# A change to a kernel

A Trainium2 kernel in Tile. Each change is traced through the code before it is run; then its result is given, and at the end why.

## The inputs

From the reference program:

~~~python
D_MODEL = 2048
BATCH = 1
SEQ = 256
DEPTH = 1
GDN_HEADS = 8
GDN_DK = 128
GDN_DV = 128
GDN_CONV = 4
GDN_CHUNK = 64
FOX_HEADS = 8
FOX_DH = 128
FOX_BLOCK = 128
MEM_LEN = 256
MEM_HEADS = 4
MEM_DH = 256
D_FF = 4 * D_MODEL
N_BRANCH = 3
EPS = 1e-6
GDN_QK = GDN_HEADS * GDN_DK
GDN_V = GDN_HEADS * GDN_DV
GDN_QKV = 2 * GDN_QK + GDN_V
FOX_W = FOX_HEADS * FOX_DH
MEM_W = MEM_HEADS * MEM_DH
IN_SPLITS = (GDN_QKV, GDN_V, GDN_HEADS, GDN_HEADS, FOX_W, FOX_W, FOX_W, FOX_HEADS, MEM_W, N_BRANCH * D_MODEL)
D_IN = 2 * GDN_QK + 2 * GDN_V + 2 * GDN_HEADS + 3 * FOX_W + FOX_HEADS + MEM_W + N_BRANCH * D_MODEL
kernel_name = "hybrid_gdn_fox_memory_block"
_drawn_inputs = setup_inputs
def setup_inputs(seed: int = 0) -> dict:
    key = jax.random.key(seed)
    ks = jax.random.split(key, 24)
    L, D = DEPTH, D_MODEL
    nrm = lambda k, shape, fan_in: jax.random.normal(k, shape, jnp.float32) * (fan_in ** -0.5)
    gain = lambda k, shape: 1.0 + 0.02 * jax.random.normal(k, shape, jnp.float32)
    a_log = jnp.log(jax.random.uniform(ks[5], (L, GDN_HEADS), jnp.float32, 1.0, 16.0))
    dt = jnp.exp(jax.random.uniform(ks[6], (L, GDN_HEADS), jnp.float32, np.log(1e-3), np.log(1e-1)))
    dt_bias = dt + jnp.log(-jnp.expm1(-dt))
    return {
        "x": jax.random.normal(ks[0], (BATCH, SEQ, D), jnp.float32),
        "mem": jax.random.normal(ks[1], (BATCH, MEM_LEN, D), jnp.float32),
        "g_mix": gain(ks[2], (L, D)),
        "w_in": nrm(ks[3], (L, D, D_IN), D),
        "conv_w": nrm(ks[4], (L, GDN_CONV, GDN_QKV), GDN_CONV),
        "a_log": a_log,
        "dt_bias": dt_bias,
        "gdn_norm_g": gain(ks[7], (L, GDN_DV)),
        "fox_b_f": jax.random.uniform(ks[8], (L, FOX_HEADS), jnp.float32, 1.0, 4.0),
        "fox_q_norm": gain(ks[9], (L, FOX_DH)),
        "fox_k_norm": gain(ks[10], (L, FOX_DH)),
        "g_mem": gain(ks[11], (L, D)),
        "w_mem_kv": nrm(ks[12], (L, D, 2 * MEM_W), D),
        "mem_q_norm": gain(ks[13], (L, MEM_DH)),
        "mem_k_norm": gain(ks[14], (L, MEM_DH)),
        "w_up_gdn": nrm(ks[15], (L, GDN_V, D), GDN_V),
        "w_up_fox": nrm(ks[16], (L, FOX_W, D), FOX_W),
        "w_up_mem": nrm(ks[17], (L, MEM_W, D), MEM_W),
        "w_out": nrm(ks[18], (L, D, D), D),
        "g_mlp": gain(ks[19], (L, D)),
        "w_ff1": nrm(ks[20], (L, D, D_FF), D),
        "w_ff2": nrm(ks[21], (L, D_FF, D), D_FF),
    }
def setup_inputs(seed=0):
    import zlib
    import numpy as np
    out = dict(_drawn_inputs(seed))
    spreads = {}
    factors = {'g_mix': 4.197,
     'gdn_norm_g': 8.0,
     'fox_q_norm': 8.0,
     'fox_k_norm': 8.0,
     'g_mem': 8.0,
     'mem_q_norm': 8.0,
     'mem_k_norm': 8.0,
     'g_mlp': 3.354}
    for name, (base, spread) in spreads.items():
        noise = np.random.default_rng([zlib.crc32(name.encode()), seed]).standard_normal(out[name].shape)
        drawn = base * np.exp(spread * noise) if base else spread * noise
        out[name] = __import__('jax').numpy.asarray(drawn.astype(out[name].dtype))
    for name, factor in factors.items():
        out[name] = (out[name] * factor).astype(out[name].dtype)
    return out
~~~

## The kernel

This version passes the check below.

~~~python
from contextlib import ExitStack
import numpy as np
import concourse.bass as bass
import concourse.tile as tile
from concourse import mybir
from concourse._compat import with_exitstack
F32 = mybir.dt.float32
F32R = mybir.dt.float32r
AF = mybir.ActivationFunctionType
ALU = mybir.AluOpType
AX = mybir.AxisListType
P = 128
D = 2048
S = 256
KT = D // P
H = 8
DFF = 4 * D
EPS = 1e-6
NEG = -1e30
C_GX, C_GM, C_GL, C_CONV = 0, 16, 32, 48
C_GDN, C_FQ, C_FK, C_MQ, C_MK, C_BIAS, C_ALOG = 144, 145, 146, 147, 149, 151, 152
NPK = 153
K_ID, K_ONE, K_GMASK, K_FMASK, K_M32, K_TBD, K_PBD, K_EV, K_OD, K_RST = (
    0, 128, 256, 640, 1024, 1152, 1156, 1160, 1161, 1162)
NCST = K_RST + 256
N4, N2, NT = 22, 7, 4
NWF, NHI, NLO = 4, 5, 5
XB = 3
PRI = 100
@with_exitstack
def body(ctx: ExitStack, tc: tile.TileContext, I, out, dbg=None):
    nc = tc.nc
    cp = ctx.enter_context(tc.tile_pool(name="cp", bufs=1))
    wp = ctx.enter_context(tc.tile_pool(name="wp", bufs=3))
    s4 = ctx.enter_context(tc.tile_pool(name="s4", bufs=N4))
    s2p = ctx.enter_context(tc.tile_pool(name="s2p", bufs=N2))
    tp = ctx.enter_context(tc.tile_pool(name="tp", bufs=2))
    sp = ctx.enter_context(tc.tile_pool(name="sp", bufs=1))
    pacc = ctx.enter_context(tc.tile_pool(name="pacc", bufs=4, space=bass.MemoryType.PSUM))
    psm = ctx.enter_context(tc.tile_pool(name="psm", bufs=4, space=bass.MemoryType.PSUM))
    dr = ctx.enter_context(tc.tile_pool(name="dr", bufs=1, space=bass.MemoryType.DRAM))
    cnt = [0]
    def nm(s):
        cnt[0] += 1
        return f"{s}{cnt[0]}"
    def t4(name, shape=(P, 4, 256), dt=F32):
        return s4.tile(list(shape), dt, tag="s4", name=nm(name))
    def t2(name, shape=(P, 2, 256), dt=F32):
        return s2p.tile(list(shape), dt, tag="s2", name=nm(name))
    class Blocks:
        def __init__(self, name, n=8, dt=F32):
            self.t = [t4(name, dt=dt) for _ in range(n // 4)]
        def __getitem__(self, k):
            if isinstance(k, slice):
                return self.t[k.start // 4][:, k.start % 4:k.start % 4 + k.stop - k.start, :]
            return self.t[k // 4][:, k % 4, :]
    class Split:
        def __init__(self, name, n=8):
            self.h, self.l = Blocks(name + "h", n, F32R), Blocks(name + "l", n, F32R)
        def __call__(self, k):
            return self.h[k], self.l[k]
    class Pairs:
        def __init__(self, name, n):
            self.t = [t4(name, (P, 2, 2, 256), F32R) for _ in range(n // 2)]
        def __call__(self, k):
            t = self.t[k // 2]
            return t[:, k % 2, 0, :], t[:, k % 2, 1, :]
        def both(self, k):
            return self.t[k // 2][:, k % 2].rearrange("p a t -> p (a t)")
    def sm():
        return psm.tile([P, 512], F32, tag="sm", name=nm("sm"))
    def acc():
        return pacc.tile([P, 512], F32, tag="acc", name=nm("acc"))
    def tap(name, ap):
        if dbg is not None and name in dbg:
            nc.sync.dma_start(dbg[name], ap)
    mm = nc.tensor.matmul
    V, A, G = nc.vector, nc.scalar, nc.gpsimd
    pk = cp.tile([P, NPK], F32, name="pk")
    cst = cp.tile([P, NCST], F32, name="cst")
    nc.sync.dma_start(pk, I["pk"])
    ident = cst[:, K_ID:K_ID + 128]
    ones = cst[:, K_ONE:K_ONE + 128]
    pwt = cp.tile([P, 4], F32, name="pwt")
    for i, e in enumerate((-0.5, 0.5, -1.0)):
        G.memset(pwt[:, i:i + 1], e)
    def power(o, a, e):
        i = {-0.5: 0, 0.5: 1, -1.0: 2}[e]
        q = o.shape[0]
        n = o.shape[1]
        G.tensor_tensor(o, a, pwt[:q, i:i + 1].to_broadcast([q, n]), ALU.pow)
    bg = []
    def spawn(gen):
        bg.append(gen)
        return gen
    def spawn_now(gen):
        next(spawn(gen))
    def tick():
        for g in list(bg):
            if next(g, 0) == 0:
                bg.remove(g)
    def finish(gen):
        while gen in bg:
            if next(gen, 0) == 0:
                bg.remove(gen)
    def wtile(n=2048):
        return wp.tile([P, n], F32, tag="wf", name=nm("wf"), bufs=NWF)
    def split_half(w, i):
        n = w.shape[1] // 2
        c = w[:, i * n:i * n + n]
        hi = wp.tile([P, n], F32R, tag="whi", name=nm("whi"), bufs=NHI)
        lo = wp.tile([P, n], F32R, tag="wlo", name=nm("wlo"), bufs=NLO)
        A.copy(hi, c)
        V.tensor_tensor(lo, c, hi.bitcast(F32), ALU.subtract)
        return hi, lo
    def weights(src, ahead=PRI):
        with tc.high_priority(ahead):
            w = wtile(src.shape[1])
            nc.sync.dma_start(w, src)
            return [split_half(w, i) for i in range(2)]
    def gemm_a(srcs, act, evac, first=None, final=False):
        ps = [acc(), acc()]
        nk = len(srcs) * 4
        for c, src in enumerate(srcs):
            parts = weights(src) if first is None else first[c]
            order = [(k4, tb) for k4 in range(4) for tb in range(2)]
            if final and c == len(srcs) - 1:
                order.sort(key=lambda o: o[1])
            for k4, tb in order:
                k = c * 4 + k4
                xh, xl = act(k)
                wh, wl = (t[:, k4 % 2 * 512:k4 % 2 * 512 + 512] for t in parts[k4 // 2])
                t = slice(tb * 128, tb * 128 + 128)
                mm(ps[tb], xh[:, t], wh, start=(k == 0), stop=False)
                mm(ps[tb], xh[:, t], wl, start=False, stop=False)
                mm(ps[tb], xl[:, t], wh, start=False, stop=(k == nk - 1))
                if final and k == nk - 1:
                    evac(tb, ps[tb])
            tick()
        for tb in range(2):
            if not final:
                with tc.high_priority(PRI + 50):
                    evac(tb, ps[tb])
    def mm3(o, wh, wl, xh, xl, first, last):
        mm(o, wh, xh, start=first, stop=False)
        mm(o, wl, xh, start=False, stop=False)
        mm(o, wh, xl, start=False, stop=last)
    def gemm_b(srcs, act, dst):
        t = t2("lo")
        for f, src in enumerate(srcs):
            ps = acc()
            parts = weights(src)
            for k in range(KT):
                wh, wl = (t_[:, k % 8 * 128:k % 8 * 128 + 128] for t_ in parts[k // 8])
                ops = [(ps, wh, act.both(k)), (ps[:, 0:256], wl, act(k)[0])]
                if k == KT - 1:
                    ops.reverse()
                for i, (o, w, x) in enumerate(ops):
                    mm(o, w, x, start=(k == 0 and i == 0), stop=(k == KT - 1 and i == 1))
            tick()
            A.copy(t[:, f, :], ps[:, 256:512])
            V.tensor_tensor(dst[:, f, :], ps[:, 0:256], t[:, f, :], ALU.add)
    def gemm_b2(srcs, act, dst):
        t = t2("lo")
        ps = [acc(), acc()]
        with tc.high_priority(PRI):
            w = [wtile(src.shape[1]) for src in srcs]
            for w_, src in zip(w, srcs):
                nc.sync.dma_start(w_, src)
            halves = [[split_half(w_, i) for w_ in w] for i in range(2)]
        for k in range(KT):
            ops = []
            for f in range(2):
                wh, wl = (t_[:, k % 8 * 128:k % 8 * 128 + 128] for t_ in halves[k // 8][f])
                ops.append((f, ps[f], wh, act.both(k)))
                ops.append((f, ps[f][:, 0:256], wl, act(k)[0]))
            ops = ops[0::2] + ops[1::2] if k < KT - 1 else ops[1::2] + ops[0::2]
            for i, (f, o, w_, x) in enumerate(ops):
                mm(o, w_, x, start=(k == 0 and i < 2), stop=(k == KT - 1 and i >= 2))
            if k % 8 == 7:
                tick()
        for f in range(2):
            A.copy(t[:, f, :], ps[f][:, 256:512])
            V.tensor_tensor(dst[:, f, :], ps[f][:, 0:256], t[:, f, :], ALU.add)
    def turned(src, n=4):
        a = s2p.tile([P, 4, n, 32], F32, tag="turn", name=nm("ta"), bufs=NT)
        V.transpose(a, src.rearrange("p (c i b) -> p b c i", b=4, i=32))
        d = dr.tile([P, 4, n * 32], F32, tag=f"turn{n}", bufs=4, name=nm("turn"))
        nc.sync.dma_start(d, a.rearrange("p b c r -> p b (c r)"))
        b = s2p.tile([P, 4, n * 32], F32, tag="turn", name=nm("tb"), bufs=NT)
        nc.sync.dma_start(b, d.rearrange("(a q) b x -> (q b) a x", a=4))
        return b.rearrange("p a (c r) -> p c a r", c=n)
    def in_32(ap):
        return ap.rearrange("p c (a r) -> p c a r", a=4)
    def load_T(src, q):
        xt = t4("xt")
        nc.sync.dma_start(xt, src[:, q * 4:q * 4 + 4, :])
        return xt
    def split_scaled(dst, xt, q, gcol, rows=None, ks=range(4)):
        for k in ks:
            g = pk[:, gcol + q * 4 + k:gcol + q * 4 + k + 1]
            h, l = dst(q * 4 + k)
            if rows is None:
                A.activation(h, xt[:, k, :], AF.Copy, scale=g)
                V.scalar_tensor_tensor(l, xt[:, k, :], g, h.bitcast(F32), ALU.mult, ALU.subtract)
            else:
                V.scalar_tensor_tensor(xt[:, k, :], xt[:, k, :], g, rows, ALU.mult, ALU.mult)
                A.copy(h, xt[:, k, :])
                V.tensor_tensor(l, xt[:, k, :], h.bitcast(F32), ALU.subtract)
    def row_stats(name, src):
        ss = sp.tile([P, 2, 2], F32, name=nm(name))
        for tb in range(2):
            for i in range(2):
                xt = t4("xs", (P, 1024))
                nc.sync.dma_start(xt, src[tb][:, i * 1024:i * 1024 + 1024])
                A.activation(xt, xt, AF.Square, accum_out=ss[:, tb, i:i + 1])
            yield 1
        st = sp.tile([P, 2], F32, name=nm(name))
        V.tensor_reduce(st, ss, AX.X, ALU.add)
        V.tensor_scalar(st, st, 1.0 / D, EPS, ALU.mult, ALU.add)
        power(rstd[name], st, -0.5)
        yield 1
    rstd = {n: sp.tile([P, 2], F32, name="rstd_" + n) for n in ("m", "x")}
    rstd_m, rstd_x = rstd["m"], rstd["x"]
    rbc = cp.tile([P, 256], F32, name="rbc")
    mact, hact = Split("m", 16), Pairs("h", 16)
    xt0, w0 = t4("xt"), wtile()
    first = [[]]
    for i in range(2):
        nc.sync.dma_start(xt0[:, 2 * i:2 * i + 2, :], I["memT"][:, 2 * i:2 * i + 2, :])
        nc.sync.dma_start(w0[:, i * 1024:i * 1024 + 1024], I["w_kv"][0, 0][:, i * 1024:i * 1024 + 1024])
    for i in range(2):
        split_scaled(mact, xt0, 0, C_GM, ks=(2 * i, 2 * i + 1))
        first[0].append(split_half(w0, i))
    for q in range(1, 4):
        split_scaled(mact, load_T(I["memT"], q), q, C_GM)
        first.append(weights(I["w_kv"][0, q], 0))
    def prep_x():
        nc.sync.dma_start(cst, I["cst"])
        yield 1
        for _ in row_stats("m", I["mem"]):
            yield 1
        for _ in row_stats("x", I["x"]):
            yield 1
        pr = sm()
        for tb in range(2):
            dg = tp.tile([P, 128], F32, tag="dg", name=nm("dg"), bufs=1)
            V.tensor_scalar(dg, ident, rstd_x[:, tb:tb + 1], None, ALU.mult)
            mm(pr[:, tb * 128:tb * 128 + 128], ones, dg, start=True, stop=True)
        A.copy(rbc, pr[:, :256])
        yield 1
        for q in range(4):
            xt = load_T(I["xT"], q)
            for i in range(2):
                split_scaled(hact, xt, q, C_GX, rbc, ks=(2 * i, 2 * i + 1))
                yield 1
    gq = cp.tile([P, 3], F32, name="gq")
    V.tensor_scalar(gq[:, 0:1], pk[:, C_FQ:C_FQ + 1], 128 ** -0.5, None, ALU.mult)
    V.tensor_scalar(gq[:, 1:3], pk[:, C_MQ:C_MQ + 2], 256 ** -0.5, None, ALU.mult)
    def head_scale(ps, rs, nh, dh, f2):
        sc = {} if rs is None else {"scale": rs}
        f = tp.tile([P, 4], F32, tag="hnf", name=nm("hnf"), bufs=4)
        sq = t2("sq", (P, 512))
        if nh == 2:
            for h in range(2):
                A.activation(sq[:, h * dh:h * dh + dh], ps[:, h * dh:h * dh + dh], AF.Square, **sc,
                             accum_out=f[:, h:h + 1])
        else:
            A.activation(sq, ps, AF.Square, **sc)
            V.tensor_reduce(f[:, :nh], sq.rearrange("p (h d) -> p h d", h=nh), AX.X, ALU.add)
        V.tensor_scalar(f[:, :nh], f[:, :nh], 1.0 / dh, EPS, ALU.mult, ALU.add)
        power(f2, f[:, :nh], -0.5)
        if rs is not None:
            V.tensor_scalar(f2, f2, rs, None, ALU.mult)
    def heads_T(n, dst, tb, gains):
        pt = turned(n)
        yield 1
        yield 1
        ng = len(gains)
        for gi, g in enumerate(gains):
            A.activation(in_32(dst[:, gi:4:ng, tb * 128:tb * 128 + 128]), pt[:, gi:4:ng], AF.Copy, scale=g)
    def key_T(ps, rs, nh, dh, dst, tb, gains):
        f2 = tp.tile([P, 4], F32, tag="hnf2", name=nm("hnf2"), bufs=4)[:, :nh]
        head_scale(ps, rs, nh, dh, f2)
        n = t2("hn", (P, 512))
        V.tensor_tensor(n.rearrange("p (h d) -> p h d", h=nh), ps.rearrange("p (h d) -> p h d", h=nh),
                        f2.unsqueeze(2).to_broadcast([P, nh, dh]), ALU.mult)
        yield 1
        yield from heads_T(n, dst, tb, gains)
    def query_T(ps, rs, nh, dh, dst, tb, gains, f2):
        head_scale(ps, rs, nh, dh, f2)
        yield from heads_T(ps, dst, tb, gains)
    def split(o_h, o_l, ps):
        A.copy(o_h, ps)
        V.tensor_tensor(o_l, ps, o_h.bitcast(F32), ALU.subtract)
    kTm = [t4("kTm") for _ in range(2)]
    vm = [t4("vm", (P, 2, 512)) for _ in range(2)]
    bg_prep = spawn(prep_x())
    for g in range(2):
        def ev(tb, ps, g=g):
            spawn_now(key_T(ps, rstd_m[:, tb:tb + 1], 2, 256, kTm[g], tb,
                            [pk[:, C_MK + i:C_MK + i + 1] for i in range(2)]))
        gemm_a([I["w_kv"][g, c] for c in range(4)], mact, ev, first if g == 0 else None)
    for g in range(2):
        def ev(tb, ps, g=g):
            A.activation(vm[g][:, tb, :], ps, AF.Copy, scale=rstd_m[:, tb:tb + 1])
        gemm_a([I["w_kv"][2 + g, c] for c in range(4)], mact, ev)
    finish(bg_prep)
    qTm = [t4("qTm") for _ in range(2)]
    fqm = sp.tile([P, 2, 4], F32, name="fqm")
    oM = Split("oM")
    def mem_attn(h):
        pl = sm()
        for tb in range(2):
            for d in range(2):
                c = h % 2 * 2 + d
                mm(pl[:, tb * 256:tb * 256 + 256], qTm[h // 2][:, c, tb * 128:tb * 128 + 128],
                   kTm[h // 2][:, c, :], start=(d == 0), stop=(d == 1))
        L = t2("Lm", (P, 2, 2, 128))
        small = lambda n: tp.tile([P, 2], F32, tag=n, name=nm(n))
        mx, sv, rs = small("mmx"), small("msv"), small("mrs")
        V.tensor_reduce(mx, pl.rearrange("p (b k) -> p b k", b=2), AX.X, ALU.max, negate=True)
        V.tensor_tensor(mx, mx, fqm[:, :, h], ALU.mult)
        for tb in range(2):
            c = slice(tb * 256, tb * 256 + 256)
            A.activation(L[:, :, tb, :], pl[:, c].rearrange("p (b k) -> p b k", b=2), AF.Exp,
                         bias=mx[:, tb:tb + 1], scale=fqm[:, tb, h:h + 1], accum_out=sv[:, tb:tb + 1])
        V.reciprocal(rs, sv)
        for tb in range(2):
            V.tensor_scalar(L[:, :, tb, :], L[:, :, tb, :], rs[:, tb:tb + 1], None, ALU.mult)
        yield 1
        pt = turned(L.rearrange("p b c k -> p (b c k)"))
        yield 1
        yield 1
        pT = t2("pTm", (P, 512))
        A.copy(in_32(pT.rearrange("p (c t) -> p c t", c=4)), pt)
        yield 1
        po = sm()
        for d in range(2):
            for kb in range(2):
                w = h % 2 * 256 + d * 128
                mm(po[:, d * 256:d * 256 + 256], vm[h // 2][:, kb, w:w + 128],
                   pT[:, kb * 256:kb * 256 + 256], start=(kb == 0), stop=(kb == 1))
        split(oM.h[2 * h:2 * h + 2], oM.l[2 * h:2 * h + 2], po.rearrange("p (a t) -> p a t", a=2))
    def mem_heads():
        for h in range(4):
            for _ in mem_attn(h):
                yield 1
            yield 1
    NR = 96
    E = []
    colb = sp.tile([P, 2, 8], F32, name="colb")
    colc = sp.tile([P, 2, 8], F32, name="colc")
    colt = sp.tile([P, 8, 6], F32, name="colt")
    d_row = dr.tile([16, 256], F32, name="d_row")
    def head_scalars():
        pssm = sm()
        wsm = weights(I["w_small"])
        for k in range(KT):
            wh, wl = (t[:, k % 8 * NR:k % 8 * NR + NR] for t in wsm[k // 8])
            mm3(pssm[:NR, :256], wh, wl, *hact(k), k == 0, k == KT - 1)
        rows = [t4("rows", (NR, 4, 256)) for _ in range(2)]
        t_, e_, u_, w_ = (rows[0][:, i, :] for i in range(4))
        r_, mn, bc = (rows[1][:, i, :] for i in range(3))
        beta, cum = bc[0:32], bc
        V.memset(bc[32:64], 0.0)
        V.tensor_scalar(t_, pssm[:NR, :256], pk[:NR, C_BIAS:C_BIAS + 1], None, ALU.add)
        A.activation(e_, t_, AF.Abs)
        A.activation(e_, e_, AF.Exp, scale=-1.0)
        V.tensor_scalar(u_, e_, 1.0, None, ALU.add)
        V.reciprocal(r_, u_)
        V.scalar_tensor_tensor(w_, u_, -1.0, e_, ALU.add, ALU.subtract)
        V.tensor_tensor(w_, w_, r_, ALU.mult)
        A.activation(e_, u_, AF.Ln)
        V.tensor_tensor(w_, e_, w_, ALU.subtract)
        V.tensor_scalar(mn, t_, 0.0, None, ALU.min)
        A.activation(beta, mn[0:32, :], AF.Exp)
        V.tensor_tensor(beta, beta, r_[0:32, :], ALU.mult)
        V.tensor_tensor(mn[64:96, :], mn[64:96, :], w_[64:96, :], ALU.subtract)
        V.tensor_tensor_scan(cum[64:96, :], ones[64:96, 0:1].to_broadcast([32, 256]), mn[64:96, :], 0.0,
                             ALU.mult, ALU.add)
        ea = sp.tile([64, 1], F32, name="ea")
        A.activation(ea[32:64, :], pk[32:64, C_ALOG:C_ALOG + 1], AF.Exp)
        V.tensor_scalar(t_[32:64, :], t_[32:64, :], 0.0, None, ALU.max)
        V.tensor_tensor(w_[32:64, :], w_[32:64, :], t_[32:64, :], ALU.add)
        V.tensor_scalar(w_[32:64, :], w_[32:64, :], ea[32:64, :], -1.0, ALU.mult, ALU.mult)
        gam = t2("gam", (64, 4, 64))
        gam_f = gam.rearrange("p c t -> p (c t)")
        V.tensor_tensor_scan(gam_f[32:64, :], cst[32:64, K_RST:K_RST + 256], w_[32:64, :], 0.0, ALU.mult, ALU.add)
        yield 1
        g_ = gam[32:64]
        gt = sp.tile([64, 4, 1], F32, name="gt")
        V.tensor_copy(gt[32:64], gam[32:64, :, 63:64])
        ct = t4("ct", (64, 4, 4, 64))
        V.memset(ct[32:64], 0.0)
        for c in range(4):
            V.tensor_scalar(ct[32:64, c, c, :], g_[:, c, :], -1.0, None, ALU.mult)
            if c < 3:
                V.tensor_scalar(ct[32:64, c + 1, c, :], g_[:, c, :], -1.0, gt[32:64, c, :], ALU.mult, ALU.add)
        for d in (2, 3):
            for c in range(4 - d):
                V.tensor_scalar(ct[32:64, c + d, c, :], ct[32:64, c + d - 1, c, :], gt[32:64, c + d - 1, :], None,
                                ALU.add)
        ct_f = ct.rearrange("p a c t -> p a (c t)")
        nc.sync.dma_start(d_row[0:8, :], gam_f[32:40, :])
        nc.sync.dma_start(d_row[8:16, :], cum[64:72, :])
        yield 1
        pcol, pct = sm(), sm()
        for tb in range(2):
            nc.tensor.transpose(pcol[:, tb * NR:tb * NR + NR], bc[:, tb * 128:tb * 128 + 128], ident[0:NR, 0:NR])
        for i, (tb, c) in enumerate(((0, 0), (0, 1), (0, 2), (0, 3), (1, 2), (1, 3))):
            nc.tensor.transpose(pct[:, i * 8:i * 8 + 8], ct_f[32:40, c, tb * 128:tb * 128 + 128],
                                ident[32:40, 32:40])
        pc2 = pcol[:, 0:2 * NR].rearrange("p (b r) -> p b r", b=2)
        V.tensor_copy(colb, pc2[:, :, 0:8])
        V.tensor_copy(colc, pc2[:, :, 64:72])
        V.tensor_copy(colt.rearrange("p h s -> p s h"), pct[:, 0:48].rearrange("p (s h) -> p s h", s=6))
    def decay(hf):
        mk = cst[:, K_GMASK:K_GMASK + 384]
        gb = t4("gb")
        nc.sync.dma_start(gb, d_row[hf * 4:hf * 4 + 4, :].partition_broadcast(P))
        e = (t4("Ea", (P, 4, 4, 64)), t2("Eb", (P, 4, 2, 64)))
        yield 1
        for b, (s0, s1) in enumerate(((0, 4), (4, 6))):
            n = (s1 - s0) * 64
            V.tensor_tensor(e[b].rearrange("p h s t -> p h (s t)"), gb[:, :, 256 - n:256],
                            mk[:, s0 * 64:s1 * 64].unsqueeze(1).to_broadcast([P, 4, n]), ALU.add)
            V.tensor_tensor(e[b], e[b], colt[:, hf * 4:hf * 4 + 4, s0:s1].unsqueeze(3).to_broadcast(
                [P, 4, s1 - s0, 64]), ALU.add)
            yield 1
        for b in range(2):
            A.activation(e[b], e[b], AF.Exp)
        E.append([t.rearrange("p h s t -> p h (s t)") for t in e])
    oA = []
    o_tok = [None, None]
    zt = []
    def conv_pair(xp, ft0, dst, then):
        y = t2("cy")
        for f in range(2):
            cw = lambda i: pk[:, C_CONV + (ft0 + f) * 4 + i:C_CONV + (ft0 + f) * 4 + i + 1]
            A.activation(y[:, f, :], xp[:, f, 1:257], AF.Copy, scale=cw(0))
            for i in range(1, 4):
                V.scalar_tensor_tensor(y[:, f, :], xp[:, f, 1 + i:257 + i], cw(i), y[:, f, :], ALU.mult, ALU.add)
        yield 1
        A.activation(dst, y, AF.Silu)
        for _ in then():
            yield 1
    def gdn_gemm(hf):
        kT, qT = t4("kT"), t4("qT")
        vt = t4("vt", (P, 2, 4, 128))
        sums = tp.tile([P, 2, 2, 4], F32, tag="sums", name=nm("sums"))
        nk = tp.tile([P, 2, 4], F32, tag="nk", name=nm("nk"))
        sc = tp.tile([P, 2, 4], F32, tag="sc", name=nm("sc"))
        rq = tp.tile([P, 2, 4], F32, tag="rq", name=nm("rq"))
        flat = lambda t: t.rearrange("p b h -> p (b h)")
        st = dict(kT=kT, qT=qT, vt=vt, rq=rq, sc=sc)
        def squares(w, pr_):
            def then():
                d = (kT, qT)[w][:, pr_ * 2:pr_ * 2 + 2, :]
                sq = t2("ksq")
                A.activation(sq, d, AF.Square)
                yield 1
                pss = sm()
                for f in range(2):
                    for tb in range(2):
                        mm(pss[:, tb * 2 + f:tb * 2 + f + 1], sq[:, f, tb * 128:tb * 128 + 128], ones[:, 0:1],
                           start=True, stop=True)
                V.tensor_scalar(sums[:, w, :, pr_ * 2:pr_ * 2 + 2],
                                pss[:, 0:4].rearrange("p (b f) -> p b f", b=2), EPS, None, ALU.add)
                if pr_ == 1 and w == 0:
                    power(flat(nk), flat(sums[:, 0]), 0.5)
                    power(flat(sc), flat(sums[:, 0]), -1.0)
                    V.tensor_tensor(sc, sc, colb[:, :, hf * 4:hf * 4 + 4], ALU.mult)
                if pr_ == 1 and w == 1:
                    power(flat(rq), flat(sums[:, 1]), -0.5)
                    V.tensor_scalar(rq, rq, 128 ** -0.5, None, ALU.mult)
            return then
        def values(vT, pr_):
            def then():
                pv = turned(vT.rearrange("p f t -> p (f t)"))
                yield 1
                yield 1
                for f in range(2):
                    for tb in range(2):
                        h = pr_ * 2 + f
                        V.tensor_scalar(vt[:, tb, h, :].rearrange("p (a r) -> p a r", a=4), pv[:, f * 2 + tb],
                                        nk[:, tb, h:h + 1], None, ALU.mult)
            return then
        last = None
        for w, base in ((0, 8), (1, 0), (2, 16)):
            for pr_ in range(2):
                ft0 = base + hf * 4 + pr_ * 2
                xp = tp.tile([P, 2, 260], F32, tag="xp", name=nm("xp"), bufs=2)
                V.memset(xp[:, :, 0:4], 0.0)
                gemm_b([I["w_qkv"][ft0], I["w_qkv"][ft0 + 1]], hact, xp[:, :, 4:260])
                if w < 2:
                    dst, then = (kT, qT)[w][:, pr_ * 2:pr_ * 2 + 2, :], squares(w, pr_)
                else:
                    vT = t2("vT")
                    dst, then = vT, values(vT, pr_)
                last = spawn(conv_pair(xp, ft0, dst, then))
        return st, last
    NB, NU = 8, 32
    def gdn_chain(hf, st):
        kT, qT, vt, rq, sc = (st[n] for n in ("kT", "qT", "vt", "rq", "sc"))
        Eh = E[hf]
        Mt = (t4("Mta"), t2("Mtb", (P, 4, 128)))
        At = (t4("Ata"), t2("Atb", (P, 4, 128)))
        def products(dst, rhs, heads):
            for h in heads:
                p = sm()
                mm(p[:, 0:256], kT[:, h, 0:128], rhs[:, h, :], start=True, stop=True)
                mm(p[:, 256:384], kT[:, h, 128:256], rhs[:, h, 128:256], start=True, stop=True)
                for tb, (a0, a1) in enumerate(((0, 256), (256, 384))):
                    V.scalar_tensor_tensor(dst[tb][:, h, :], p[:, a0:a1], sc[:, tb, h:h + 1], Eh[tb][:, h, :],
                                           ALU.mult, ALU.mult)
        for hs in ((0, 1), (2, 3)):
            products(Mt, kT, hs)
            yield 1
        dM = dr.tile([2, 4, P, 32], F32, tag="dM", bufs=2, name=nm("dM"))
        for b in range(4):
            q = slice(b * 32, b * 32 + 32)
            for tb in range(2):
                nc.sync.dma_start(dM[tb, :, q, :].rearrange("h j i -> j h i"), Mt[tb][q, :, q])
        Mu = t4("Mu", (NU, 32, 32))
        nc.sync.dma_start(Mu, dM.rearrange("t h (b j) i -> (t h b) j i", b=4))
        X = t4("X", (NU, 32, 32))
        G.memset(X, 0.0)
        G.memset(X.rearrange("p a b -> p (a b)")[:, 0:1024:33], 1.0)
        for hs in ((0, 1), (2, 3)):
            products(At, qT, hs)
            yield 1
        for j in range(31):
            n = 31 - j
            t = tp.tile([NU, 256], F32, tag="Xt", name=nm("Xt"), bufs=1)[:, 0:n * (j + 1)].rearrange(
                "p (i c) -> p i c", i=n)
            V.tensor_tensor(t, Mu[:, j, j + 1:32].unsqueeze(2).to_broadcast([NU, n, j + 1]),
                            X[:, j:j + 1, 0:j + 1].to_broadcast([NU, n, j + 1]), ALU.mult)
            V.tensor_tensor(X[:, j + 1:32, 0:j + 1], X[:, j + 1:32, 0:j + 1], t, ALU.subtract)
            if j % XB == XB - 1:
                yield 1
        dX = dr.tile([NU, 1024], F32, tag="dX", bufs=2, name=nm("dX"))
        nc.sync.dma_start(dX, X.rearrange("p i c -> p (i c)"))
        Tc, TTc = (t2(n, (P, NB, 32)) for n in ("Tc", "TTc"))
        nc.sync.dma_start(Tc, dX.rearrange("(u b) (i c) -> (b i) u c", b=4, c=32))
        Ms = t4("Ms", (P, 2, 4, 128))
        for tb in range(2):
            G.tensor_tensor(Ms[:, tb], Mt[tb][:, :, 0:128],
                            cst[:, K_M32:K_M32 + 128].unsqueeze(1).to_broadcast([P, 4, 128]), ALU.mult)
        yield 1
        V.transpose(TTc.rearrange("p u c -> p (u c)"), Tc.rearrange("p u c -> p (u c)"))
        TTbd = t4("TTbd", (P, NB, 4, 32))
        V.tensor_tensor(TTbd, TTc.unsqueeze(2).to_broadcast([P, NB, 4, 32]),
                        cst[:, K_TBD:K_TBD + 4].unsqueeze(1).unsqueeze(3).to_broadcast([P, NB, 4, 32]), ALU.mult)
        yield 1
        p1 = sm()
        for u in range(NB):
            mm(p1[:, u * 32:u * 32 + 32], Ms[:, u // 4, u % 4, :], Tc[:, u, :], start=True, stop=True)
        Pc = t2("Pc", (P, NB, 32))
        A.copy(Pc, p1[:, 0:256].rearrange("p (u c) -> p u c", u=NB))
        Pbd = t4("Pbd", (P, NB, 4, 32))
        V.tensor_tensor(Pbd, Pc.unsqueeze(2).to_broadcast([P, NB, 4, 32]),
                        cst[:, K_PBD:K_PBD + 4].unsqueeze(1).unsqueeze(3).to_broadcast([P, NB, 4, 32]), ALU.mult)
        yield 1
        p2 = sm()
        for u in range(NB):
            mm(p2[:, u * 32:u * 32 + 32], Pbd[:, u].rearrange("p a c -> p (a c)"), TTc[:, u, :], start=True, stop=True)
        TT = t4("TT", (P, NB, 4, 32))
        p2v = p2[:, 0:256].rearrange("p (u c) -> p u c", u=NB)
        for hv in range(2):
            q = slice(hv * 64, hv * 64 + 64)
            G.memset(TT[q, :, 2 - 2 * hv:4 - 2 * hv, :], 0.0)
            V.tensor_scalar(TT[q, :, 2 * hv, :], TTc[q], cst[q, K_EV:K_EV + 1], None, ALU.mult)
            V.scalar_tensor_tensor(TT[q, :, 2 * hv + 1, :], TTc[q], cst[q, K_OD:K_OD + 1], p2v[q],
                                   ALU.mult, ALU.subtract)
        TTf = TT.rearrange("p u a c -> p u (a c)")
        yield 1
        hc = lambda h: slice(h * 128, h * 128 + 128)
        v4 = lambda p: p.rearrange("p (h d) -> p h d", h=4)
        us = []
        for tb in range(2):
            vb = vt[:, tb]
            if tb == 1:
                pm = sm()
                for h in range(4):
                    mm(pm[:, hc(h)], Mt[0][:, h, 128:256], us[0][:, h, :], start=True, stop=True)
                V.tensor_tensor(vb, vb, v4(pm), ALU.subtract)
                yield 1
            pa = sm()
            for h in range(4):
                mm(pa[0:64, hc(h)], TTf[0:64, tb * 4 + h, 0:64], vb[0:64, h, :], start=True, stop=True)
            ua = t2("ua", (P, 4, 128))
            A.copy(ua[0:64], v4(pa)[0:64])
            yield 1
            pb = sm()
            for h in range(4):
                mm(pb[:, hc(h)], Mt[tb][0:64, h, 0:128], ua[0:64, h, :], start=True, stop=True)
            V.tensor_tensor(vb[64:128], vb[64:128], v4(pb)[64:128], ALU.subtract)
            yield 1
            pu = sm()
            for h in range(4):
                mm(pu[:, hc(h)], TTf[:, tb * 4 + h, :], vb[:, h, :], start=True, stop=True)
            u = t2("u", (P, 4, 128))
            A.copy(u, v4(pu))
            us.append(u)
            yield 1
        u0, u1 = us
        o = t4("o_tok", (P, 2, 4, 128))
        oss = tp.tile([P, 2, 4], F32, tag="oss", name=nm("oss"))
        junk = tp.tile([P, 128], F32, tag="oj", name=nm("oj"), bufs=1)
        p9s = []
        for tb in range(2):
            p9 = sm()
            for h in range(4):
                mm(p9[:, hc(h)], At[0][:, h, tb * 128:tb * 128 + 128], u0[:, h, :], start=True, stop=(tb == 0))
                if tb == 1:
                    mm(p9[:, hc(h)], At[1][:, h, :], u1[:, h, :], start=False, stop=True)
            p9s.append(p9)
            for h in range(4):
                A.activation(junk, p9[:, hc(h)], AF.Square, scale=rq[:, tb, h:h + 1], accum_out=oss[:, tb, h:h + 1])
        V.tensor_scalar(oss, oss, 1.0 / 128, EPS, ALU.mult, ALU.add)
        fr = tp.tile([P, 2, 4], F32, tag="fr", name=nm("fr"))
        power(fr.rearrange("p b h -> p (b h)"), oss.rearrange("p b h -> p (b h)"), -0.5)
        V.tensor_tensor(fr, fr, rq, ALU.mult)
        yield 1
        for tb in range(2):
            V.tensor_tensor(o[:, tb], v4(p9s[tb]), fr[:, tb, :].unsqueeze(2).to_broadcast([P, 4, 128]), ALU.mult)
        while len(zt) <= hf:
            yield 1
        V.tensor_tensor(o, o, zt[hf].rearrange("p b (h d) -> p b h d", h=4), ALU.mult)
        yield 1
        while len(oA) <= hf:
            oA.append(Split("oA", 4))
        pts = [turned(o[:, tb].rearrange("p h d -> p (h d)")) for tb in range(2)]
        yield 1
        yield 1
        for tb in range(2):
            t = slice(tb * 128, tb * 128 + 128)
            oh, ol = (in_32(x.t[0][:, :, t]) for x in (oA[hf].h, oA[hf].l))
            gcol = pk[:, C_GDN:C_GDN + 1]
            A.activation(oh, pts[tb], AF.Copy, scale=gcol)
            for c in range(4):
                V.scalar_tensor_tensor(ol[:, c], pts[tb][:, c], gcol, oh[:, c].bitcast(F32), ALU.mult, ALU.subtract)
            yield 1
    oB = []
    FS = ((0, 128), (128, 384))
    def fox_gemm(g):
        qT, kT, v = t4("qTf"), t4("kTf"), t4("vf", (P, 2, 512))
        fq = tp.tile([P, 2, 4], F32, tag="fqf", name=nm("fqf"))
        def ev_q(tb, ps):
            spawn_now(query_T(ps, None, 4, 128, qT, tb, [gq[:, 0:1]], fq[:, tb, :]))
        def ev_k(tb, ps):
            spawn_now(key_T(ps, None, 4, 128, kT, tb, [pk[:, C_FK:C_FK + 1]]))
        def ev_v(tb, ps):
            A.copy(v[:, tb, :], ps)
        for i, ev in enumerate((ev_q, ev_k, ev_v)):
            gemm_a([I["w_fox"][2 * i + g, c] for c in range(4)], hact, ev)
        return qT, kT, v, fq
    def fox_attn(g, qT, kT, v, fq):
        oB.append(Split("oB", 4))
        cum_bc = t4("cum_bc")
        nc.sync.dma_start(cum_bc, d_row[8 + g * 4:12 + g * 4, :].partition_broadcast(P))
        fmask = cst[:, K_FMASK:K_FMASK + 384]
        yield 1
        for hp_ in range(2):
            L = tp.tile([P, 2, 384], F32, tag="Lf", name=nm("Lf"), bufs=2)
            for f in range(2):
                h = hp_ * 2 + f
                pl = sm()
                mm(pl[:, 0:128], qT[:, h, 0:128], kT[:, h, 0:128], start=True, stop=True)
                mm(pl[:, 128:384], qT[:, h, 128:256], kT[:, h, :], start=True, stop=True)
                for tb, (a0, a1) in enumerate(FS):
                    c = g * 4 + h
                    V.scalar_tensor_tensor(L[:, f, a0:a1], fmask[:, a0:a1], colc[:, tb, c:c + 1],
                                           cum_bc[:, h, 0:a1 - a0], ALU.add, ALU.subtract)
                    V.scalar_tensor_tensor(L[:, f, a0:a1], pl[:, a0:a1], fq[:, tb, h:h + 1], L[:, f, a0:a1],
                                           ALU.mult, ALU.add)
            yield 1
            small = lambda n: tp.tile([P, 2, 2], F32, tag=n, name=nm(n))
            mx, sv, rs = small("fmx"), small("fsv"), small("frs")
            for b, (a0, a1) in enumerate(FS):
                V.tensor_reduce(mx[:, :, b:b + 1], L[:, :, a0:a1], AX.X, ALU.max, negate=True)
            for f in range(2):
                for b, (a0, a1) in enumerate(FS):
                    A.activation(L[:, f, a0:a1], L[:, f, a0:a1], AF.Exp, bias=mx[:, f, b:b + 1],
                                 accum_out=sv[:, f, b:b + 1])
            V.reciprocal(rs, sv)
            for f in range(2):
                for b, (a0, a1) in enumerate(FS):
                    V.tensor_scalar(L[:, f, a0:a1], L[:, f, a0:a1], rs[:, f, b:b + 1], None, ALU.mult)
            yield 1
            pts = [turned(L[:, f, :], 3) for f in range(2)]
            yield 1
            yield 1
            pTs = []
            for f in range(2):
                pT = t2("pTf", (P, 384))
                A.copy(in_32(pT.rearrange("p (c t) -> p c t", c=3)), pts[f])
                pTs.append(pT)
            yield 1
            po = sm()
            for f in range(2):
                h = hp_ * 2 + f
                mm(po[:, f * 256:f * 256 + 256], v[:, 0, h * 128:h * 128 + 128], pTs[f][:, 0:256],
                   start=True, stop=False)
                mm(po[:, f * 256 + 128:f * 256 + 256], v[:, 1, h * 128:h * 128 + 128], pTs[f][:, 256:384],
                   start=False, stop=True)
            hs = slice(hp_ * 2, hp_ * 2 + 2)
            split(oB[g].h[hs], oB[g].l[hs], po.rearrange("p (a t) -> p a t", a=2))
            yield 1
    y, yT = [], []
    def tok_tiles(name):
        t = [[t4(name, (P, 1024)) for _ in range(2)] for _ in range(2)]
        return lambda tb, g: t[tb][g // 2][:, g % 2 * 512:g % 2 * 512 + 512]
    def gate(br, g, dst):
        def ev(tb, ps):
            A.activation(dst(tb), ps, AF.Sigmoid)
        gemm_a([I["w_gate"][br * 4 + g, c] for c in range(4)], hact, ev)
    def y_T(tb, g):
        pt = turned(y[0](tb, g))
        yield 1
        yield 1
        t = slice(tb * 128, tb * 128 + 128)
        split(in_32(yT[0].h.t[g][:, :, t]), in_32(yT[0].l.t[g][:, :, t]), pt)
        yield 1
    def up(br, g, act, gt, last=False):
        def ev(tb, ps):
            ys = y[0](tb, g)
            if gt is None:
                V.tensor_tensor(ys, ps, ys, ALU.mult)
                return
            V.tensor_tensor(gt[tb], ps, gt[tb], ALU.mult)
            V.tensor_tensor(ys, ys, gt[tb], ALU.add)
            if last:
                spawn_now(y_T(tb, g))
        gemm_a([I["w_up"][br, g, c] for c in range(2)], act, ev)
    def combine(br, act, last):
        for g in range(4):
            gt = [tp.tile([P, 512], F32, tag="gt", name=nm("gt"), bufs=2) for _ in range(2)]
            gate(br, g, lambda tb: gt[tb])
            up(br, g, act, gt, last)
    for g in range(2):
        def ev(tb, ps, g=g):
            spawn_now(query_T(ps, None, 2, 256, qTm[g], tb, [gq[:, 1 + i:2 + i] for i in range(2)],
                              fqm[:, tb, 2 * g:2 * g + 2]))
        gemm_a([I["w_mq"][g, c] for c in range(4)], hact, ev)
    hs_gen = spawn(head_scalars())
    next(hs_gen)
    spawn(mem_heads())
    def decays():
        while hs_gen in bg:
            yield 1
        for hf in range(2):
            for _ in decay(hf):
                yield 1
    dec = spawn(decays())
    st0, last0 = gdn_gemm(0)
    def chain_after(hf, st, last):
        while last in bg or len(E) <= hf:
            yield 1
        for _ in gdn_chain(hf, st):
            yield 1
    c0 = spawn(chain_after(0, st0, last0))
    st1, last1 = gdn_gemm(1)
    c1 = spawn(chain_after(1, st1, last1))
    for g in range(2):
        ztile = t4("zt", (P, 2, 512))
        def ev(tb, ps, ztile=ztile):
            A.activation(ztile[:, tb, :], ps, AF.Silu)
        gemm_a([I["w_z"][g, c] for c in range(4)], hact, ev)
        zt.append(ztile)
    f0 = fox_gemm(0)
    a0 = spawn(fox_attn(0, *f0))
    y.append(tok_tiles("y"))
    for g in range(4):
        gate(0, g, lambda tb: y[0](tb, g))
    finish(c0)
    finish(c1)
    for g in range(4):
        up(0, g, lambda k: oA[k // 4](k % 4), None)
    f1 = fox_gemm(1)
    a1 = spawn(fox_attn(1, *f1))
    combine(2, oM, False)
    finish(a0)
    finish(a1)
    yT.append(Split("y", 16))
    combine(1, lambda k: oB[k // 4](k % 4), True)
    xcol = tok_tiles("x2")
    for tb in range(2):
        for i in range(4):
            nc.sync.dma_start(xcol(tb, i), I["x"][tb][:, i * 512:i * 512 + 512])
    s2 = sp.tile([P, 2, 4], F32, name="s2")
    h2 = Pairs("h2", 16)
    def x2_T(tb, g):
        xs = xcol(tb, g)
        if g < 3:
            pt = turned(xs)
            yield 1
            yield 1
            pts = [pt[:, c] for c in range(4)]
            wide = lambda ap: ap.rearrange("p (a r) -> p a r", a=4)
        else:
            pt = sm()
            for c in range(4):
                nc.tensor.transpose(pt[:, c * 128:c * 128 + 128], xs[:, c * 128:c * 128 + 128], ident)
            pts = [pt[:, c * 128:c * 128 + 128] for c in range(4)]
            wide = lambda ap: ap
        for c in range(4):
            k = g * 4 + c
            t = slice(tb * 128, tb * 128 + 128)
            gc = pk[:, C_GL + k:C_GL + k + 1]
            o_h, o_l = (wide(b_[:, t]) for b_ in h2(k))
            A.activation(o_h, pts[c], AF.Copy, scale=gc)
            V.scalar_tensor_tensor(o_l, pts[c], gc, o_h.bitcast(F32), ALU.mult, ALU.subtract)
        junk = t2("sq", (P, 512))
        A.activation(junk, xs, AF.Square, accum_out=s2[:, tb, g:g + 1])
        yield 1
    for g in range(4):
        def ev(tb, ps, g=g):
            xs = xcol(tb, g)
            V.tensor_tensor(xs, xs, ps, ALU.add)
            (spawn_now if g < 3 else spawn)(x2_T(tb, g))
        gemm_a([I["w_out"][g, c] for c in range(4)], yT[0], ev)
    tick()
    s2s = sp.tile([P, 2], F32, name="s2s")
    V.tensor_reduce(s2s, s2, AX.X, ALU.add)
    V.tensor_scalar(s2s, s2s, 1.0 / D, EPS, ALU.mult, ALU.add)
    r2 = sp.tile([P, 2], F32, name="r2")
    V.reciprocal(r2, s2s)
    for q in range(4):
        u = Split("u", 16)
        for fp in range(8):
            r = t2("fr")
            gemm_b2([I["w_ff1"][q * 16 + fp * 2 + i] for i in range(2)], h2, r)
            A.activation(r, r, AF.Relu)
            V.tensor_tensor(r, r, r, ALU.mult)
            sl = slice(fp * 2, fp * 2 + 2)
            split(u.h[sl], u.l[sl], r)
        for g in range(4):
            def ev(tb, ps, g=g):
                xs = xcol(tb, g)
                n = 256 if q == 3 and g == 3 else 512
                for i in range(0, 512, n):
                    V.scalar_tensor_tensor(xs[:, i:i + n], ps[:, i:i + n], r2[:, tb:tb + 1], xs[:, i:i + n],
                                           ALU.mult, ALU.add)
                    if q == 3:
                        nc.sync.dma_start(out[tb * 128:tb * 128 + 128, g * 512 + i:g * 512 + i + n], xs[:, i:i + n])
            gemm_a([I["w_ff2"][g, q * 4 + c] for c in range(4)], u, ev, final=(q == 3 and g == 3))
def constants():
    c = np.zeros((P, NCST), np.float32)
    p = np.arange(P)
    c[:, K_ID:K_ID + 128] = np.eye(P)
    c[:, K_ONE:K_ONE + 128] = 1.0
    i = np.arange(256)
    c[:, K_GMASK:K_GMASK + 256] = np.where(p[:, None] > i[None, :], NEG, 0.0)
    c[:, K_GMASK + 256:K_GMASK + 384] = np.where(p[:, None] > i[None, :128], NEG, 0.0)
    c[:, K_FMASK:K_FMASK + 128] = np.where(i[None, :128] > p[:, None], NEG, 0.0)
    c[:, K_FMASK + 128:K_FMASK + 384] = np.where(i[None, :] > p[:, None] + 128, NEG, 0.0)
    jb, ib = p[:, None] // 32, np.arange(128)[None, :] // 32
    c[:, K_M32:K_M32 + 128] = (jb % 2 == 0) & (ib == jb + 1)
    b4 = np.arange(4)[None, :]
    c[:, K_TBD:K_TBD + 4] = b4 == jb
    c[:, K_PBD:K_PBD + 4] = (jb % 2 == 1) & (b4 == jb - 1)
    c[:, K_EV] = p // 32 % 2 == 0
    c[:, K_OD] = p // 32 % 2 == 1
    c[:, K_RST:K_RST + 256] = i[None, :] % 64 != 0
    return c
def prep(inp):
    f = {k: np.asarray(v) for k, v in inp.items()}
    w = f["w_in"][0]
    def blk_a(w):
        K, N = w.shape
        return np.ascontiguousarray(
            w.reshape(K // 512, 4, 128, N // 512, 512).transpose(3, 0, 2, 1, 4)).reshape(N // 512, K // 512, P, 2048)
    def blk_b(w):
        K, N = w.shape
        return np.ascontiguousarray(
            w.reshape(K // 128, 128, N // 128, 128).transpose(2, 1, 0, 3)).reshape(N // 128, P, K)
    def xT(x):
        return np.ascontiguousarray(x.reshape(256, 16, 128).transpose(2, 1, 0))
    x, mem = f["x"][0], f["mem"][0]
    sm = np.zeros((D, 96), np.float32)
    sm[:, 0:8] = w[:, 4096:4104]
    sm[:, 32:40] = w[:, 4104:4112]
    sm[:, 64:72] = w[:, 7184:7192]
    pk = np.zeros((P, NPK), np.float32)
    col = lambda v: v.reshape(-1, P).T
    pk[:, C_GX:C_GX + 16] = col(f["g_mix"][0])
    pk[:, C_GM:C_GM + 16] = col(f["g_mem"][0])
    pk[:, C_GL:C_GL + 16] = col(f["g_mlp"][0])
    pk[:, C_CONV:C_CONV + 96] = f["conv_w"][0].reshape(4, 24, P).transpose(2, 1, 0).reshape(P, 96)
    pk[:, C_GDN:C_GDN + 1] = col(f["gdn_norm_g"][0])
    pk[:, C_FQ:C_FQ + 1] = col(f["fox_q_norm"][0])
    pk[:, C_FK:C_FK + 1] = col(f["fox_k_norm"][0])
    pk[:, C_MQ:C_MQ + 2] = col(f["mem_q_norm"][0])
    pk[:, C_MK:C_MK + 2] = col(f["mem_k_norm"][0])
    pk[32:40, C_BIAS] = f["dt_bias"][0]
    pk[64:72, C_BIAS] = f["fox_b_f"][0]
    pk[32:40, C_ALOG] = f["a_log"][0]
    return {
        "x": np.ascontiguousarray(x.reshape(2, P, D)),
        "mem": np.ascontiguousarray(mem.reshape(2, P, D)),
        "xT": xT(x), "memT": xT(mem),
        "pk": pk, "cst": constants(),
        "w_small": np.ascontiguousarray(sm.reshape(16, P, 96).transpose(1, 0, 2)).reshape(P, 16 * 96),
        "w_qkv": blk_b(w[:, 0:3072]),
        "w_z": blk_a(w[:, 3072:4096]),
        "w_fox": blk_a(w[:, 4112:7184]),
        "w_mq": blk_a(w[:, 7192:8216]),
        "w_gate": blk_a(w[:, 8216:14360]),
        "w_kv": blk_a(f["w_mem_kv"][0]),
        "w_up": np.stack([blk_a(f[n][0]) for n in ("w_up_gdn", "w_up_fox", "w_up_mem")]),
        "w_out": blk_a(f["w_out"][0]),
        "w_ff1": blk_b(f["w_ff1"][0]),
        "w_ff2": blk_a(f["w_ff2"][0]),
    }
def kernel(**inputs):
    import concourse.bacc as bacc
    from concourse.bass_utils import run_bass_kernel_spmd
    arrays = prep(inputs)
    nc = bacc.Bacc("TRN2", target_bir_lowering=False, num_devices=1)
    aps = {k: nc.dram_tensor(k, v.shape, F32, kind="ExternalInput").ap() for k, v in arrays.items()}
    out = nc.dram_tensor("out", (S, D), F32, kind="ExternalOutput").ap()
    with tile.TileContext(nc) as tc:
        body(tc, aps, out)
    r = run_bass_kernel_spmd(nc, [arrays], core_ids=[0])
    return r.results[0]["out"].reshape(1, S, D)
~~~

## The check

Each version is built for the chip and then run in the instruction-level simulator with its race detector on. The run must end, and the outputs must be finite and agree with the reference within bounds. A version can fail by a data race, a semaphore race, a deadlock, NaN or inf, wrong values, a read of memory that it has not written, or a refusal by the build. The simulator fills memory that was never written with NaN and refuses most reads of bytes that still belong to an earlier tile. Tile gives a tile its slot at its first write; tiles of one tag take their slots in the order in which the code first writes them, while other ready work may be reordered; a deadlock over slots is found when the kernel is built. The race detector takes semaphore waits and drains, with what follows from them, as order. Queue order serves between TensorE's matmuls and transposes, except in the row-tile case below; on another engine it does not order a compute instruction's write after an earlier compute instruction's read, whatever the distance. It also counts as data races, when nothing orders them, two engines on one PSUM bank and 32-partition quadrant, reads included; two matmuls from different row tiles of one tiling mode into one bank and quadrant; and two Pool instructions in which different Q7 cores both read or both write the same 16 partitions, the cores being counted from each operand's start partition. A wait on an engine's compute instruction covers its earlier compute instructions. Most reads of SBUF or PSUM bytes last written under another tensor's name are refused, padding included.

## Change 1, to the kernel above

~~~diff
--- before.py
+++ after.py
@@ -25,7 +25,7 @@
 NCST = K_RST + 256
 N4, N2, NT = 22, 7, 4
 NWF, NHI, NLO = 4, 5, 5
-XB = 3
+XB = 2
 PRI = 100
 @with_exitstack
 def body(ctx: ExitStack, tc: tile.TileContext, I, out, dbg=None):
@@ -773,14 +773,13 @@
     a0 = spawn(fox_attn(0, *f0))
     y.append(tok_tiles("y"))
     for g in range(4):
-        gate(0, g, lambda tb: y[0](tb, g))
+        gate(2, g, lambda tb: y[0](tb, g))
+        up(2, g, oM, None)
+    f1 = fox_gemm(1)
+    a1 = spawn(fox_attn(1, *f1))
     finish(c0)
     finish(c1)
-    for g in range(4):
-        up(0, g, lambda k: oA[k // 4](k % 4), None)
-    f1 = fox_gemm(1)
-    a1 = spawn(fox_attn(1, *f1))
-    combine(2, oM, False)
+    combine(0, lambda k: oA[k // 4](k % 4), False)
     finish(a0)
     finish(a1)
     yT.append(Split("y", 16))
~~~

### Trace

1. The diff, in order.
 - `XB = 3` becomes `XB = 2`: the `j` loop of `gdn_chain` yields more often, so later first writes under tag `s4` (22 slots) move in code order.
 - The four `gate(0, g, ...)` become `gate(2, g, ...)` plus `up(2, g, oM, None)`, touching `y`, `oM` and tag `acc`.
 - `fox_gemm(1)` and `a1` now precede `finish(c0)`/`finish(c1)`.
 - `combine(0, oA)` replaces `combine(2, oM, False)`.

2. Arithmetic: branch 2 initialises `y` as gate times up, branch 0 is added, then branch 1 with `last`. The three-branch sum is kept. `w_gate` index `br * 4 + g` stays in 0..11.

3. Is `oM` written before `up(2, 0)` in code order? `mem_heads` needs 5 `next` calls per head, 20 in all, plus one to end. The two `gdn_gemm` calls give 12 ticks each, 24. It is complete, so that question closes.

4. Tick numbers, counted from the first tick of `gdn_gemm(0)`: `gdn_gemm(0)` 1-12, `gdn_gemm(1)` 13-24, z 25-32, `fox_gemm(0)` 33-44, gate(2,0) 45-48, up(2,0) 49-50. `last0` ends at 16 and `c0` starts there; `last1` ends at 28 and `c1` starts there.

5. The `j` loop. At XB=3 it yields at j=2,5,...,29, 10 times; at XB=2 at j=1,3,...,29, 15 times. For `c1`: Mt at 28-29, `Mu`/`X`/At at 30-31, loop yields 32-46, `Ms` at 47, `TTbd` at 48, `Pbd` at 49, `TT` at 50. At XB=3 `Pbd` came at 44, before `y`. For `c0`: `TT` at 38, `p9` at 46, `o` at 47, its `turned` at 48, `oA` at 50.

6. Other `s4` first writes: `qTf` at 38, `kTf` at 43, `vf` after 44, `cum_bc` at 45. `y` gets two tiles (one per `tb`) after tick 48, because `gate(2, 0, ...)` evacuates there. So both `y` tiles precede `c1`'s `Pbd` in tag order.

7. What still holds a slot when `Pbd` of `c1` asks?
 - `hact`, `Pairs("h", 16)`: 8.
 - `oM`, `Split("oM")`: 4, read until `up(2, 3)`.
 - `zt[1]`: 1, read with `o` of `c1`.
 - `vt`, `Mta`, `Ata` of `c1`: 3.
 - `qTf`, `kTf`, `vf`, `cum_bc`: 4.
 - `y`: 2.
 
 The sum is 22, the whole of N4. Already free or freeable: `Mu`, `X` (after `dX`), `Ms` (after `p1`), `TTbd` (never read), `o` and `zt[0]` of `c0`.

8. Can other ready work free one of the 22 first? `vt`, `Mta` and `Ata` need `u` or `ua`, which need `TT`, which needs `p2`, whose matmul reads `Pbd`. `zt[1]` waits on the same chain. `oM` and `hact` need later groups; g=2 first writes another pair of `y` tiles, later in tag `s4`.

9. Can the fox tiles go early? `qTf` and `kTf` are last read at hp_=1, tick 52, through `pl = sm()`. Tag `sm` is also written in code order, and `p2 = sm()` of `c1` (tick 50) stands before it, its first write needing `Pbd`. So `pl` at 52 cannot be written first. `vf` is read by hp_=1's `po`, later still. None of `qTf`, `kTf` and `vf` is released without `Pbd`.

10. Does this method also condemn the passing code? There `Pbd` asks at 44 with hact 8, oM 4, zt 1, c1's three, `qTf`, `kTf`: 18 held, so it fits. Later `cum_bc` finds 22 held (`oA` 2 and `TT` included), but `Mta` is freed by `pm` at tick 49, which needs no later `s4` tile; `pl` at 46 takes only two of four `sm` slots. `y` then gets the slots of `vt` and `TT`. The method agrees with a pass, so the two cases differ.

11. Remaining places: `a1` follows `a0`, so `oB` order holds; `finish(c0)` and `finish(c1)` precede `oA` use. No new engine operand form appears.

12. The forecast is a slot cycle on tag `s4`: `Pbd` of the second chain needs a 23rd slot while the holders likely wait, directly or through tag order, on `Pbd`. It rests on code order alone and should be found when the kernel is built, before any value is computed.

Verdict before the run: it deadlocks (chance of passing: 12 in 100).

### Result

The version deadlocked.

~~~text
DeadlockException: Deadlock detected!
Tile X597_3221 (needed by I-3222, InstMemset from kernel.py::528) is waiting for a slot of tag 's4' of pool 's4' (bufs=22); all of that tag's slots are held by Ata434_2353, Ea301_1632, Mta432_2351, Mta570_3101, Mu461_2501, Mu596_3219, X462_2503, h10_100, h11_101, h12_102, h13_103, h14_104, h15_105, h16_106, h9_99, oMh162_886, oMh163_887, oMl164_888, oMl165_889, vt241_1307, vt387_2104, zt535_2914.
Tile acc672_3548 (needed by I-3560, InstMatmult from kernel.py::134) is waiting for a slot of tag 'acc' of pool 'pacc' (bufs=4); all of that tag's slots are held by acc577_3118, acc578_3119, acc622_3336, acc623_3337.
Tile whi696_3667 (needed by I-3669, InstTensorCopy from kernel.py::113) is waiting for a slot of tag 'whi' of pool 'wp' (bufs=5); all of that tag's slots are held by whi675_3552, whi677_3556, whi685_3605, whi687_3609, whi694_3663.
Tile wf743_3879 (needed by I-3880, InstDMACopy from kernel.py::119) is waiting for a slot of tag 'wf' of pool 'wp' (bufs=4); all of that tag's slots are held by wf693_3661, wf702_3708, wf720_3774, wf735_3833.
If the tiles on a line above must be live at the same time, raise bufs= for their tag or give some of them another tag.
  line 923, in kernel: with tile.TileContext(nc) as tc:
~~~

## Trying a fix

`X597_3221` is the second chain's `X` and waits on 's4'. Five of the 22 holders belong to `c0`: `vt241`, `Mta432`, `Ata434`, `Mu461` and `X462`. `Mu461` and `X462` are in use until the `j` loop of `c0` ends. With `XB = 2` that loop yields at ticks 20-34 and ends at 35. `c1` sets up `X597` at tick 30 and enters its own loop at 32. The loops share tag "Xt" (`bufs=1`), written in code order, so `c0`'s j=26 stands behind `c1`'s j=0, which reads `X597`: a cycle. With `XB = 3`, `c0` issues j=30 and `dX` at tick 30, before `c1`'s `X`. `XB = 2` set it off. A repair must end the first loop before that `X`.

~~~diff
--- before.py
+++ after.py
@@ -26,5 +26,5 @@
 N4, N2, NT = 22, 7, 4
 NWF, NHI, NLO = 4, 5, 5
-XB = 2
+XB = 3
 PRI = 100
 @with_exitstack
~~~

All of `c0`'s "Xt" writes again precede `c1`'s `X`, and `Pbd` of `c1` returns to tick 44, before `y`. The branch swap stays. `fox_gemm(1)` still runs at ticks 69-80, after both chains. Until 68, `oM` and `oA` are both live, as before; afterwards `oA`'s four tiles replace `oM`'s four. The new risk is the second `y` pair, now after tick 60: 8+4+4+2+4 is exactly 22, the earlier peak, once `vf` is freed at 57. Chance of passing: 91 in 100.

The patched version passed the check.

The run confirms that ending `c0`'s loop before `c1`'s `X` cures the fault for the check, and that the new order of branches builds and gives right values; the patched version was not run on a chip. It gives up the finer yielding of `XB = 2` and keeps the rest. A separate "Xt" tag was not run. The message does not list tag `Xt`; that link of the cycle is read from the code. The try's "A repair must end the first loop before that `X`" is too strict: this cycle also opens where that `X` gets a slot without waiting for the first loop, or where the two loops do not share a tag.

## Why change 1 failed

The rule that decides the case stands in the check: tiles of one tag are first written in code order. So a later `Xt` tile of one chain cannot pass an earlier one of the other chain, even when its own inputs are ready. Before the change, `XB = 3` protected these lines: `c0` ended its loop at tick 30 and `c1` began its own at 32, so no `Xt` tile of one chain stood among the other's.

On a chip. The build stops while the instructions are being ordered, so no program exists and nothing reaches a chip.

The trace in hindsight. Right outcome, wrong cause: the build stops at the second chain's `X`, far before `Pbd`. Step 12 decided the verdict and is false where it forecasts `Pbd` of the second chain as the tile on which the build stops.

Step 7 is false where it says "Already free or freeable: `Mu`, `X` (after `dX`)" and lists `zt[0]`: `c0` still holds its `Mu` and `X`, `zt[0]` waits for `c0`'s output, and `c0`'s `dX` is never reached.

Step 5 counted `c1`'s loop at 32-46, and its `TT` of `c0` at 38 puts `c0`'s `j` loop at 20-35, but the overlap on `Xt` was not tested. Whether the `Pbd` cycle would also bite with `XB = 2` was not run; the patched version puts `Pbd` at 44, before `y` after 48, so it lacks it.

To carry over. When a change alters how often interleaved generators yield, recount the ticks where two instances use one tag, and check whether the earlier instance's later tile falls behind a tile of the later instance that waits, itself or through what it reads, for a slot the earlier one holds.
